# A change to a kernel

A Trainium2 kernel in Tile for eight cores. Each change is traced through the code before it is run; then its result is given, and at the end why.

## The inputs

From the reference program:

~~~python
D_MODEL = 1024
BATCH = 1
SEQ = 1024
DEPTH = 1
N_MLSTM_HEADS = 4
MLSTM_WIDTH = D_MODEL // 2
V_HEAD_DIM = MLSTM_WIDTH // N_MLSTM_HEADS
QK_HEAD_DIM = V_HEAD_DIM // 2
QK_WIDTH = N_MLSTM_HEADS * QK_HEAD_DIM
N_GATES = 4 * N_MLSTM_HEADS
CHUNK = 128
N_FOURIER_GROUPS = 4
FOURIER_WIDTH = D_MODEL - MLSTM_WIDTH
FOURIER_GROUP_DIM = FOURIER_WIDTH // N_FOURIER_GROUPS
MIX_WIDTH = MLSTM_WIDTH + FOURIER_WIDTH
IN_SPLITS = [QK_WIDTH, QK_WIDTH, MLSTM_WIDTH, MLSTM_WIDTH, FOURIER_WIDTH, N_GATES]
IN_COLS = sum(IN_SPLITS)
D_FF = 4 * D_MODEL
N_MOD = 6
ALPHA = (2 * DEPTH) ** 0.25
BETA = (8 * DEPTH) ** -0.25
LN_EPS = 1e-5
kernel_name = "hybrid_mlstm_fnet_deepnorm_adaln_block"
_first_inputs = setup_float32
_narrow_inputs = setup_float32
~~~

The reference program's inputs, by name, type and shape, before any split over the cores:

~~~text
x: bfloat16 [1, 1024, 1024]
c: bfloat16 [1, 1024]
w_ada: bfloat16 [1, 1024, 6144]
b_ada: bfloat16 [1, 6144]
w_in: bfloat16 [1, 1024, 2064]
b_gate: bfloat16 [1, 16]
mlstm_norm_w: bfloat16 [1, 512]
w_out: bfloat16 [1, 1024, 1024]
ln1_g: bfloat16 [1, 1024]
ln1_b: bfloat16 [1, 1024]
w_ff1: bfloat16 [1, 1024, 4096]
b_ff1: bfloat16 [1, 4096]
w_ff2: bfloat16 [1, 4096, 1024]
b_ff2: bfloat16 [1, 1024]
ln2_g: bfloat16 [1, 1024]
ln2_b: bfloat16 [1, 1024]
~~~

## The kernel

This version passes the check below. Parts that the changes do not touch are left out, as marked.

~~~python
import numpy as np
import ml_dtypes
import concourse.bass as bass
import concourse.tile as tile
from concourse import mybir
from concourse.libnrt import PhysicalAddress, get_dma_mask_from_physical, logical_to_physical_core_id
from concourse.kernels.custom_comms.operand import DstId, remote_transfer
F32 = mybir.dt.float32
BF = mybir.dt.bfloat16
ALU = mybir.AluOpType
ACT = mybir.ActivationFunctionType
AX = mybir.AxisListType
ALPHA = 2 ** 0.25
EPS = 1e-5
GROUP = [list(range(8))]
SHARE = {"fo": "P", "fq": "Sw", "rr": "wps", "x1p": "wp", "yy": "wp", "rx": "ln1_t", "h2": "xn", "x1": "qS", "tF": "ab", "pmf": "ab", "pmb": "wv", "tf": "ax"}
def input_shard_spec():
    all8 = ("core_a", "core_b", "hbm")
    return {
        "x": (None, all8, None),
        "w_ff1": (None, None, "hbm"),
        "b_ff1": (None, "hbm"),
        "w_ff2": (None, "hbm", None),
    }
# ... lines 25 to 37 left out
def _peer(phys):
    return phys ^ 1
def _send(cc, arm, dst_phys, src, dst, sem):
    pa = PhysicalAddress.from_phys(dst_phys)
    mask = get_dma_mask_from_physical(arm.pa.phys, dst_phys)
    cc.remote_dma_fused([remote_transfer(
        dst_ids=[DstId(rid=pa.rid, pnc=pa.pnc)], dma_engine_mask=mask,
        remote_sem=sem.sem, src=src, dst=dst)])
    return bin(mask).count("1")
def _swap(tc, cc, src, dst, sem):
    n = 0
    for arm in tc.SwitchCoreId([mybir.EngineType.Pool], n=256):
        n = _send(cc, arm, _peer(arm.pa.phys), src, dst, sem)
    trig = cc.last_trigger
    cc.wait_inc(sem, n, acquire=[dst])
    return trig
def _join(tc, cc, pairs, sem):
    n = 0
    for arm in tc.SwitchCoreId([mybir.EngineType.Pool], n=256):
        h = arm.logical % 2
        n = 0
        for src, dst in pairs:
            for phys in (_peer(arm.pa.phys), arm.pa.phys):
                n += _send(cc, arm, phys, src, dst(h), sem)
    cc.wait_inc(sem, n, acquire=[dst(h) for _, dst in pairs for h in (0, 1)])
def kernel(tc, ins, outs):
    nc = tc.nc
    V, S, G, T = nc.vector, nc.scalar, nc.gpsimd, nc.tensor
# ... lines 66 to 89 left out
    def after(later, earlier):
        tc.add_manual_dep(later.ins, earlier.ins.name, mybir.DependencyInfo(
            mybir.DependencyClass.Sync, mybir.DependencyReason.DATA), reason="order")
    with tc.tile_pool(name="sb", bufs=1) as sb, \
            tc.tile_pool(name="ps", bufs=8, space=bass.MemoryType.PSUM) as pp, \
            tc.manual_schedule(engines={mybir.EngineType.PE, mybir.EngineType.DVE, mybir.EngineType.Activation}):
        def bank(shape=(128, 512), dt=F32):
            return pp.tile(list(shape), dt, name="bank", tag="b")
        def st(shape, dt, name):
            return sb.tile(list(shape), dt, name=name, tag=SHARE.get(name, name))
# ... lines 100 to 106 left out
        w2t = st([128, 16, 1024], BF, "w2t")
# ... lines 108 to 168 left out
        G.tensor_copy(out=selE[0:64, :, 0:64], in_=idt[0:64, 384:392].unsqueeze(2).broadcast_to([64, 8, 64]))
        G.tensor_copy(out=selE[64:128, :, 64:128], in_=idt[64:128, 392:400].unsqueeze(2).broadcast_to([64, 8, 64]))
        def warm(n):
            wb = bank()
            for _ in range(n):
                T.matmul(wb[:], lhsT=wz[:, 0:128], rhs=wz[:], start=True, stop=True)
        def ln_stats(src, name):
            stt = st([128, 2, 6], F32, name + "_st")
            mv = st([128, 2], F32, name + "_mv")
            rs = st([128, 1], F32, name + "_rs")
            V.bn_stats(out=stt[:, 0], in_=src[:, 0:512])
            V.bn_stats(out=stt[:, 1], in_=src[:, 512:1024])
            V.bn_aggr(out=mv[:], in_=stt[:])
            S.activation(out=rs[:], in_=mv[:, 1:2], func=ACT.Ln, bias=epst[:])
            S.activation(out=rs[:], in_=rs[:], func=ACT.Exp, scale=-0.5)
            return mv, rs
        ce = st([128, 8], F32, "ce")
        S.activation(out=ce[:], in_=cvec[:], func=ACT.Exp, scale=-1.0)
        mv, rs = ln_stats(xs, "lnx")
        V.tensor_scalar(out=ce[:], in0=ce[:], scalar1=1.0, scalar2=None, op0=ALU.add)
        V.reciprocal(out=ce[:], in_=ce[:])
        cact = st([128, 8], BF, "cact")
        V.tensor_tensor(out=cact[:], in0=ce[:], in1=cvec[:], op=ALU.mult)
        xn = st([128, 1024], BF, "xn")
        V.tensor_scalar(out=xn[:], in0=xs[:], scalar1=mv[:, 0:1], scalar2=rs[:], op0=ALU.subtract, op1=ALU.mult)
        def gemv(w, b, n, pm, ms):
            for m in ms:
                for k in range(8):
                    T.matmul(pm[:, m:m + 1], lhsT=w[:, k, m * 128:(m + 1) * 128], rhs=cact[:, k:k + 1], start=(k == 0), stop=False)
                T.matmul(pm[:, m:m + 1], lhsT=b[0:1, m * 128:(m + 1) * 128], rhs=one1[:, 0:1], start=False, stop=True)
        hown = st([128, 8, 128], BF, "hown")
        warm(2)
        cf = st([128, 5, 128], F32, "cf")
        V.tensor_copy(out=cf[:, 0:3], in_=idt[:, 0:384].rearrange("p (a b) -> p a b", a=3))
        bigm = st([128, 2, 128], BF, "bigm")
        V.tensor_scalar(out=bigm[:], in0=cf[:, 1:3], scalar1=-30000.0, scalar2=30000.0, op0=ALU.mult, op1=ALU.add)
        for hf in range(2):
# ... lines 206 to 209 left out
            if hf == 0:
                S.copy(out=hown[:, 0:4], in_=pt[:])
            else:
                V.tensor_copy(out=hown[:, 4:8], in_=pt[:])
        pm1 = bank((128, 2))
        gemv(wadaA, badaA, 2, pm1, (0, 1))
        modm = st([128, 2], F32, "modm")
        V.tensor_copy(out=modm[:], in_=pm1[:])
        V.memset(cf[:, 3], 1.0)
        V.tensor_copy(out=cf[:, 4], in_=idt[:, 127::-1])
        idf, triF, triB, ones, flip = [cf[:, i, :] for i in range(5)]
        negm = st([64, 16], F32, "negm")
        V.tensor_copy(out=negm[:], in_=idt[0:64, 400:416])
        selM = st([128, 2, 8], F32, "selM")
        G.tensor_copy(out=selM[:, 0], in_=selE[:, :, 0])
        G.tensor_copy(out=selM[:, 1], in_=selE[:, :, 64])
        def mask(d):
            Mb = bank((128, 4, 128))
            T.matmul(Mb[:], lhsT=idb, rhs=bigm[:, d, :].unsqueeze(1).broadcast_to([128, 4, 128]), start=True, stop=False, skip_group_check=True)
            return Mb
        masks = {(0, 0): mask(0), (1, 1): mask(1)}
        warm(3)
        hall = [w1t[:, i, :].rearrange("p (b c) -> p b c", c=256) for i in range(4)]
        gall = st([128, 8, 16], F32, "gall")
# ... lines 234 to 236 left out
        def scale_wp(k):
            V.tensor_scalar(out=wps[:, k], in0=wp[:, k], scalar1=sc1[:, k:k + 1], scalar2=None, op0=ALU.mult)
        with tc.collective(replica_groups=GROUP, shared_outs=[h_[:] for h_ in hall] + [modA[:], gall[:]], sems=6) as cc:
            def send_h(i):
                return cc.remote_dma_broadcast_einops(hall[i][:], hown[:, 2 * i:2 * i + 2].rearrange("p k s -> p (k s)"), remote_sem=cc.sems[2 + i], repeat="R p f -> S p R f")
            i0 = cc.remote_dma_broadcast_einops(modA[:], modm[:], remote_sem=cc.sems[0], repeat="R p f -> S p R f")
            ih = [send_h(0), send_h(1)]
            cc.wait_inc(cc.sems[0], i0, acquire=[modA[:]])
            mA = modA[:].rearrange("p r m -> p (r m)")
            V.tensor_scalar(out=sc1[:], in0=mA[:, 8:16], scalar1=1.0, scalar2=None, op0=ALU.add)
            w16s = st([128, 8, 16], BF, "w16s")
            V.tensor_tensor(out=w16s[:], in0=w16[:], in1=sc1[:].unsqueeze(2).broadcast_to([128, 8, 16]), op=ALU.mult)
            V.tensor_copy(out=shb[:], in_=mA[:, 0:8])
            pg = bank((128, 16))
            for k in range(8):
                T.matmul(pg[:], lhsT=shb[:, k:k + 1].broadcast_to([128, 128]), rhs=w16[:, k, :], start=(k == 0), stop=False)
            for k in range(8):
                T.matmul(pg[:], lhsT=hown[:, k, :], rhs=w16s[:, k, :], start=False, stop=(k == 7))
            pb = bank((128, 128))
            for k in range(8):
# ... lines 257 to 266 left out
            scale_wp(1)
            V.tensor_tensor(out=gown[:], in0=pg[:], in1=bg16[:], op=ALU.add)
            for k in range(2, 8):
                scale_wp(k)
# ... lines 271 to 286 left out
        def proj(k, what="qv"):
            hv = hall[k // 2][:].rearrange("p r (k s) -> p r k s", k=2)
            if "q" in what:
                T.matmul(qk[:], lhsT=wps[:, k, 128:256], rhs=hv[:, bass.ds(halfp * 4, 4), k % 2, :], start=(k == 0), stop=(k == 7))
            if "v" in what:
                for b in range(8):
                    T.matmul(vz[b // 4][:, b % 4, :], lhsT=hv[:, b, k % 2, :], rhs=wps[:, k, 0:128], start=(k == 0 and b % 4 == 0), stop=(k == 7), skip_group_check=True)
# ... lines 294 to 296 left out
        V.tensor_copy(out=gates[:].rearrange("p d g (c o) -> p c (d g) o", o=1),
                      in_=gall[:].rearrange("p c (g h) -> p c g h", h=4)[:, :, :, bass.ds(headv, 1)])
# ... lines 299 to 301 left out
        V.scalar_tensor_tensor(out=af[:], in0=fgate, scalar=-1.0, in1=fgate, op0=ALU.mult, op1=ALU.max)
        S.activation(out=af[:], in_=af[:], func=ACT.Exp, scale=-1.0)
        S.activation(out=af[:], in_=af[:], func=ACT.Ln, bias=1.0)
        lf = st([128, 2, 8], F32, "lf")
        V.scalar_tensor_tensor(out=lf[:], in0=fgate, scalar=0.0, in1=af[:], op0=ALU.min, op1=ALU.subtract)
        onesv = cf[:, 3, 0:7]
        V.tensor_tensor_scan(out=px[:, 0, 1:8], data0=onesv, data1=lf[:, 0, 0:7], initial=0.0, op0=ALU.mult, op1=ALU.add)
        V.tensor_tensor_scan(out=px[:, 1, 6::-1], data0=onesv, data1=lf[:, 1, 7:0:-1], initial=0.0, op0=ALU.mult, op1=ALU.add)
# ... lines 310 to 315 left out
        V.tensor_copy(out=Fs[:], in_=Fp[:])
        a4 = a2[:, 0:144].rearrange("p (d x) -> p d x", x=72)[:, :, 0:64].rearrange("p d (b e) -> p d b e", e=32)[:, :, :, 0:8]
        V.tensor_tensor(out=a4, in0=igate.unsqueeze(2).broadcast_to([128, 2, 2, 8]), in1=Fs[:].unsqueeze(2).broadcast_to([128, 2, 2, 8]), op=ALU.subtract)
        At = bank((64, 128))
        T.matmul(At[:], lhsT=a2[:, 0:64], rhs=idf, start=True, stop=False)
# ... lines 321 to 325 left out
        ko = st([64, 512], BF, "ko")
        S.activation(out=ko[:], in_=qk[64:128, :], func=ACT.Identity, bias=bqk[64:128, 0:1])
        S.activation(out=qo[:], in_=qk[0:64, :], func=ACT.Identity, bias=bqk[0:64, 1:2], scale=0.125)
        Ml = st([64, 128], F32, "Ml")
        V.tensor_tensor_scan(out=Ml[:], data0=At[:], data1=zer[:], initial=0.0, op0=ALU.max, op1=ALU.max)
        dg = st([16, 16], F32, "dg")
        V.tensor_scalar(out=dg[:], in0=idf[0:16, 0:16], scalar1=Ml[0:16, 127:128], scalar2=None, op0=ALU.mult)
        Xp = bank((64, 16))
        T.matmul(Xp[:], lhsT=ones[0:16, 0:64], rhs=dg[:], start=True, stop=True)
        V.tensor_tensor(out=xm[:, 0:16], in0=Xp[:], in1=negm[:], op=ALU.add)
        pmx = st([64, 1], F32, "pmx")
        V.tensor_reduce(out=pmx[:], in_=xm[:], axis=AX.X, op=ALU.max)
        dgp = st([16, 16], F32, "dgp")
        V.tensor_scalar(out=dgp[:], in0=idf[0:16, 0:16], scalar1=pmx[0:16], scalar2=None, op0=ALU.mult)
        Md = st([64, 128], F32, "Md")
        DD = st([128, 128], BF, "DD")
        V.tensor_scalar(out=Md[:], in0=Ml[:], scalar1=pmx[:], scalar2=pmx[:], op0=ALU.max, op1=ALU.subtract)
        V.tensor_copy(out=DD[0:64], in_=Md[:])
        V.tensor_tensor(out=DD[32:64], in0=Md[32:64], in1=DD[32:64], op=ALU.subtract)
        V.tensor_copy(out=DD[64:128], in_=DD[0:64, ::-1])
        proj(3, "v")
# ... lines 347 to 349 left out
        exb = st([128, 2, 8], F32, "exb")
        V.tensor_tensor(out=exb[:], in0=a4[:, :, 0, :], in1=pmb[:].rearrange("p (d c) -> p d c", d=2), op=ALU.subtract)
        proj(5, "v")
        qT = st([128, 1024], BF, "qT")
# ... lines 354 to 358 left out
        S.copy(out=Atc[:], in_=At[:])
        nA = st([64, 128], F32, "nA")
        LA = st([128, 128], BF, "LA")
        qev = S.activation(out=nA[:], in_=Atc[:], func=ACT.Identity, bias=pmx[:], scale=-1.0)
        S.activation(out=LA[0:64], in_=Atc[:], func=ACT.Identity, bias=pmx[:], scale=-1.0)
        for d_ in (
                nc.sync.dma_start(out=dft[:], in_=d_t[:, :].rearrange("p (a b c) -> p a b c", a=4, b=2)),
                nc.sync.dma_start(out=cdw[:], in_=d_cd[:, :].rearrange("p (a b c) -> p a b c", a=2, b=2)),
                nc.sync.dma_start(out=wo[:, 4:8], in_=win_k[:, 4:8, 1024:1536])):
            after(d_, qev)
        V.tensor_scalar(out=Mx[0:32], in0=Ml[0:32], scalar1=pmx[0:32], scalar2=None, op0=ALU.max)
        dg2 = st([16, 2, 16], F32, "dg2")
        V.tensor_scalar(out=dg2[:, 0], in0=idf[0:16, 0:16], scalar1=Mx[0:16, 127:128], scalar2=None, op0=ALU.mult)
        V.tensor_scalar(out=dg2[:, 1], in0=idf[0:16, 0:16], scalar1=Md[0:16, 127:128], scalar2=-1.0, op0=ALU.mult, op1=ALU.mult)
        V.tensor_copy(out=Mx[64:96], in_=Mx[0:32, ::-1])
        P = st([128, 2, 8, 128], BF, "P")
        eS = st([128, 1024], BF, "eS")
        qS = st([128, 1024], BF, "qS")
        def build_P(hf, d, full=False):
            Mb = masks.pop((hf, d)) if (hf, d) in masks else mask(d)
            if full:
                T.matmul(Mb[:], lhsT=LA[:], rhs=selE[:, 4 * hf:4 * hf + 4, 64 * d:64 * d + 1].broadcast_to([128, 4, 128]), start=False, stop=False, skip_group_check=True)
            for q in range(4):
                T.matmul(Mb[:, q, :], lhsT=selE[:, 4 * hf + q, 64 * d:64 * d + 1].broadcast_to([128, 128]), rhs=DD[:], start=False, stop=(q == 3), skip_group_check=True)
            if full:
                S.activation(out=P[:, d, 4 * hf:4 * hf + 4], in_=Mb[:], func=ACT.Exp, scale=-1.0)
            else:
                for q in range(4):
                    S.activation(out=P[:, d, 4 * hf + q], in_=Mb[:, q], func=ACT.Exp, scale=-1.0, bias=exb[:, d, 4 * hf + q:4 * hf + q + 1])
        def build_eS(hf):
            eb = bank((128, 4, 128))
            for q in range(4):
                T.matmul(eb[:, q, :], lhsT=selE[:, 4 * hf + q, :], rhs=DD[:], start=True, stop=True)
            S.activation(out=eS[:, 512 * hf:512 * hf + 512], in_=eb[:].rearrange("p a b -> p (a b)"), func=ACT.Exp, scale=-1.0)
        proj(6, "v")
        build_P(0, 0)
        V.tensor_tensor(out=LA[32:64], in0=nA[32:64], in1=LA[32:64], op=ALU.subtract)
        V.tensor_copy(out=LA[64:128], in_=LA[0:64, ::-1])
        xp = bank((128, 3, 16))
# ... lines 398 to 400 left out
        ex = st([128, 3, 16], F32, "ex")
        V.tensor_tensor(out=ex[:, 0].rearrange("p (d c) -> p d c", d=2), in0=a4[:, :, 0, :], in1=xp[:, 0, :].rearrange("p (d c) -> p d c", d=2), op=ALU.subtract)
        V.tensor_copy(out=ex[:, 1], in_=xp[:, 1])
        V.scalar_tensor_tensor(out=ex[:, 2], in0=Fs[:].rearrange("p d c -> p (d c)"), scalar=-1.0, in1=xp[:, 2], op0=ALU.mult, op1=ALU.subtract)
        S.activation(out=ex[:], in_=ex[:], func=ACT.Exp)
        exs = ex[:].rearrange("p w (d c) -> p w d c", d=2)
        build_P(1, 1)
        zp = st([128, 2, 4, 64], BF, "zp")
        for g in range(2):
            sl = slice(4 * g, 4 * g + 4)
            V.tensor_tensor(out=vaug[:, sl, 0:64], in0=vz[g][:, :, 0:64], in1=browB[:].unsqueeze(1).broadcast_to([128, 4, 64]), op=ALU.add)
        zs = st([128, 8, 64], BF, "zs")
# ... lines 413 to 416 left out
        G.tensor_tensor(out=zp[:, 0], in0=zs[:, 0:4], in1=zs[:, 4:8], op=ALU.add)
        G.tensor_tensor(out=zp[:, 1], in0=zs[:, 0:4], in1=zs[:, 4:8], op=ALU.subtract)
        ax = st([128, 1024], F32, "ax")
        with tc.collective(replica_groups=GROUP, shared_outs=[abr[:], hr[:], modG[:]], sems=3) as cc:
# ... lines 421 to 431 left out
            for hf in range(2):
                sp = bank((128, 4, 128))
                for q in range(4):
                    cs = slice((4 * hf + q) * 128, (4 * hf + q) * 128 + 128)
                    T.matmul(sp[:, q, :], lhsT=kT[:, cs], rhs=qT[0:64, cs], start=True, stop=True)
                S.copy(out=Ssb[:, 4 * hf:4 * hf + 4], in_=sp[:])
# ... lines 438 to 455 left out
            for k in range(4):
                for i, o in enumerate((Es, Os)):
                    T.matmul(o, lhsT=zp[:, i, k, :], rhs=dft[:, k, i, :], start=(k == 0), stop=(k == 3))
            def v4(ap):
                return ap.rearrange("p (r t) -> p r t", t=64)
            S.copy(out=ab[:, 0:4, 0, 0, :], in_=v4(Es[:, 0:256]))
            S.copy(out=ab[:, 4:8, 0, 0, :], in_=v4(Es[:, 256:0:-1]))
            S.activation(out=ab[:, 0, 0, 0, 0:1], in_=Es[:, 0:1], func=ACT.Identity, bias=bqk[0:64, 2:3])
            modb = st([128, 16], BF, "modb")
            cc.wait_inc(cc.sems[2], i3, acquire=[modG[:]])
# ... lines 466 to 471 left out
            C = st([128, 7, 65], F32, "C")
# ... lines 473 to 476 left out
            def mod_row(n0):
                gbs = []
                for hf in range(2):
                    gb = bank((128, 4, 128))
                    for q in range(4):
                        n = n0 + 4 * hf + q
                        T.matmul(gb[:, q, :], lhsT=modb[:, n:n + 1].broadcast_to([128, 128]), rhs=idb, start=True, stop=True)
                    gbs.append(gb)
                return gbs
            def mod_out(dst, gbs):
                for hf, gb in enumerate(gbs):
                    S.activation(out=dst[:, 512 * hf:512 * hf + 512], in_=gb[:].rearrange("p a b -> p (a b)"), func=ACT.Identity, bias=1.0)
            def weigh(hf, d, eng):
                eng.tensor_tensor(out=Sw[:, d, 4 * hf:4 * hf + 4], in0=Ssb[:, 4 * hf:4 * hf + 4], in1=P[:, d, 4 * hf:4 * hf + 4], op=ALU.mult)
            weigh(0, 0, V)
            c0 = V.tensor_copy(out=C[:, 0], in_=kv[:, 0])
            after(G.tensor_scalar(out=ax[:], in0=xs[:], scalar1=ALPHA, scalar2=None, op0=ALU.mult), c0)
            for d_ in (
                    nc.sync.dma_start(out=wout[:, 4:8], in_=wos[:, 4:8]),
# ... lines 496 to 510 left out
            def gate_o(op_, ks_):
                for k in ks_:
                    T.matmul(op_[:], lhsT=hmo[:, k, :], rhs=wo[:, k, :], start=(k == 0), stop=(k == 7))
# ... lines 514 to 516 left out
            def num(pairs):
                nb = [bank((128, 4, 65)) for _ in pairs]
                for q in range(4):
                    for (hf, d), b_ in zip(pairs, nb):
                        ch = 4 * hf + q
                        T.matmul(b_[:, q, :], lhsT=Sw[:, d, ch, :], rhs=vaug[:, ch, :], start=True, stop=(ch == 7 * d))
                    for (hf, d), b_ in zip(pairs, nb):
                        ch = 4 * hf + q
                        j = (ch - 1) if d == 0 else (6 - ch)
                        if j >= 0:
                            T.matmul(b_[:, q, :], lhsT=qS[64 * d:64 * d + 64, ch * 128:ch * 128 + 128], rhs=Cb[64 * d:64 * d + 64, j, :], start=False, stop=True)
                return nb
            def div(nm):
                for hf in range(2):
                    sl = slice(4 * hf, 4 * hf + 4)
                    for d in range(2):
                        dp = nm[hf, d][:, :, 64:65]
                        V.scalar_tensor_tensor(out=den[:, sl, d:d + 1], in0=dp, scalar=-1.0, in1=flv[:, sl, d:d + 1], op0=ALU.mult, op1=ALU.max)
                for hf in range(2):
                    sl = slice(4 * hf, 4 * hf + 4)
                    for d in range(2):
                        V.tensor_tensor(out=den[:, sl, d:d + 1], in0=nm[hf, d][:, :, 64:65], in1=den[:, sl, d:d + 1], op=ALU.max)
                V.reciprocal(out=den[:], in_=den[:])
                for hf in range(2):
                    sl = slice(4 * hf, 4 * hf + 4)
                    for d in range(2):
                        V.tensor_tensor(out=hd[:, sl, d], in0=nm[hf, d][:, :, 0:64], in1=den[:, sl, d].unsqueeze(2).broadcast_to([128, 4, 64]), op=ALU.mult)
                return V.tensor_tensor(out=hs_[:], in0=hd[:, :, 0], in1=hd[:, :, 1], op=ALU.add)
            def scale_wout(k, eng):
                return eng.tensor_tensor(out=wout[:, k], in0=wout[:, k], in1=g1b[:], op=ALU.mult)
            i1 = cc.remote_dma_broadcast_einops(abr[:], ab[:].rearrange("p r a w t -> p r (a w t)"), remote_sem=cc.sems[0], rearrange="R P S F -> S P R F")
            trig_ab = cc.last_trigger
# ... lines 549 to 560 left out
            eg = st([128, 512], F32, "eg")
            S.activation(out=eg[:], in_=op_[:], func=ACT.Exp, scale=-1.0)
            hs_done = div(nm)
            cc.wait_inc(cc.sems[0], i1, acquire=[abr[:]])
            i2 = cc.remote_dma_broadcast_einops(hr[:], hs_[:], remote_sem=cc.sems[1], rearrange="R P S F -> S P R F")
            trig_h = cc.last_trigger
            k0 = scale_wout(0, V)
            V.tensor_scalar(out=eg[:], in0=eg[:], scalar1=1e18, scalar2=None, op0=ALU.min)
            scale_wout(1, V)
            for k in (3, 2):
# ... lines 571 to 580 left out
        def load_w1(i, dep):
            after(nc.sync.dma_start(out=w1t[:, :, 512 * i:512 * i + 512], in_=w1s[:, :, 512 * i:512 * i + 512]), dep)
# ... lines 583 to 591 left out
        S.copy(out=yT[:, 4:8], in_=fp[:].rearrange("p g t w -> p g (t w)"))
        sg = st([128, 512], BF, "sg")
        S.activation(out=eg[:], in_=eg[:], func=ACT.Ln, bias=1.0)
        S.activation(out=sg[:], in_=eg[:], func=ACT.Exp, scale=-1.0)
        mf = [bank(), bank()]
        for k in range(4, 8):
            for hf in range(2):
                T.matmul(mf[hf][:], lhsT=yT[:, k, :], rhs=wout[:, k, 512 * hf:512 * hf + 512], start=(k == 4), stop=(k == 7))
        tF = st([128, 1024], F32, "tF")
        def fourier(hf):
            hs = slice(512 * hf, 512 * hf + 512)
            V.tensor_tensor(out=tF[:, hs], in0=mf[hf][:], in1=g1b[:, hs], op=ALU.mult)
        hrv = hr[:].rearrange("p (h j) e -> p h (j e)", j=2)
        hst = st([128, 4, 6], F32, "hst")
        hmv = st([128, 4, 2], F32, "hmv")
        hrs = st([128, 4], F32, "hrs")
        yn = st([128, 4, 128], BF, "yn")
        for h in range(4):
            V.bn_stats(out=hst[:, h], in_=hrv[:, h])
        for h in range(4):
            V.bn_aggr(out=hmv[:, h], in_=hst[:, h])
        S.activation(out=hrs[:].unsqueeze(2), in_=hmv[:, :, 1:2], func=ACT.Ln, bias=epst[:])
        S.activation(out=hrs[:], in_=hrs[:], func=ACT.Exp, scale=-0.5)
        gate = st([128, 512], BF, "gate")
        V.tensor_tensor(out=gate[:], in0=sg[:], in1=rows["mlstm_norm_w"][:], op=ALU.mult)
        hnb = st([128, 4], F32, "hnb")
        V.scalar_tensor_tensor(out=hnb[:].unsqueeze(2), in0=hmv[:, :, 0:1], scalar=-1.0, in1=hrs[:].unsqueeze(2), op0=ALU.mult, op1=ALU.mult)
        for h in range(4):
            if h < 2:
                V.tensor_scalar(out=yn[:, h], in0=hrv[:, h], scalar1=hmv[:, h, 0:1], scalar2=hrs[:, h:h + 1], op0=ALU.subtract, op1=ALU.mult)
            else:
                S.activation(out=yn[:, h], in_=hrv[:, h], func=ACT.Identity, scale=hrs[:, h:h + 1], bias=hnb[:, h:h + 1])
        fourier(0)
        V.tensor_tensor(out=yn[:], in0=yn[:], in1=gate[:].rearrange("p (h e) -> p h e", h=4), op=ALU.mult)
        warm(4)
        yp = bank((128, 4, 128), BF)
        for h in range(4):
            T.transpose(yp[:, h, :], yn[:, h, :], idb)
        fourier(1)
        XP = [slice(0, 384), slice(384, 768), slice(768, 1024)]
        for p in XP:
            G.tensor_tensor(out=ax[:, p], in0=ax[:, p], in1=tF[:, p], op=ALU.add)
        V.tensor_copy(out=yT[:, 0:4], in_=yp[:])
        mx = [bank(), bank(), bank()]
        x1p = st([128, 1024], F32, "x1p")
        def stat_tiles(name):
            return st([128, 3], F32, name + "_s"), st([128, 2], F32, name + "_q"), st([128, 6], F32, name + "_c")
        junk = st([128, 640], BF, "junk")
        def squares(src, bias, out_):
            S.activation(out=junk[:, 0:src.shape[1]], in_=src, func=ACT.Square, bias=bias, accum_out=out_)
        def rsqrt(c, q_):
            S.activation(out=c[:, 5:6], in_=q_, func=ACT.Ln, scale=1.0 / 1024, bias=c[:, 4:5])
            S.activation(out=c[:, 5:6], in_=c[:, 5:6], func=ACT.Exp, scale=-0.5)
        def minus_mean(c, s_):
            V.tensor_scalar(out=c[:, 1:2], in0=c[:, 3:4], scalar1=s_[:, 2:3], scalar2=-1.0 / 1024, op0=ALU.add, op1=ALU.mult)
        as_, aq, ac = stat_tiles("sa")
        bs_, bq, bc = stat_tiles("sc")
        ah, bh = st([128, 1], F32, "sa_h"), st([128, 1], F32, "sc_h")
        for i, p in enumerate(XP):
            w = p.stop - p.start
            for k in (0, 1, 3, 2):
                T.matmul(mx[i][:, 0:w], lhsT=yT[:, k, :], rhs=wout[:, k, p], start=(k == 0), stop=(k == 2))
            V.scalar_tensor_tensor(out=x1p[:, p], in0=ax[:, p], scalar=1.0, in1=mx[i][:, 0:w], op0=ALU.mult, op1=ALU.add, accum_out=as_[:, i:i + 1])
            if i == 0:
                V.tensor_scalar(out=ah[:], in0=as_[:, 0:1], scalar1=-1.0 / 384, scalar2=None, op0=ALU.mult)
                squares(x1p[:, p], ah[:], aq[:, 0:1])
            elif i == 1:
                V.tensor_tensor(out=ac[:, 3:4], in0=as_[:, 0:1], in1=as_[:, 1:2], op=ALU.add)
        minus_mean(ac, as_)
        squares(x1p[:, 384:1024], ac[:, 1:2], aq[:, 1:2])
        x1 = st([128, 1024], BF, "x1")
        t1 = st([128, 1024], F32, "ln1_t")
        lg = rows["ln1_g"]
        pg = slice(0, 256)
        G.tensor_tensor(out=t1[:, pg], in0=x1p[:, pg], in1=lg[:, pg], op=ALU.mult)
        def centre(p):
            V.scalar_tensor_tensor(out=t1[:, p], in0=x1p[:, p], scalar=ac[:, 1:2], in1=lg[:, p], op0=ALU.add, op1=ALU.mult)
        V.tensor_scalar(out=ac[:, 0:1], in0=aq[:, 0:1], scalar1=1024 * EPS, scalar2=1.0 / 1024, op0=ALU.add, op1=ALU.mult)
        V.tensor_scalar(out=ac[:, 2:3], in0=ac[:, 1:2], scalar1=ah[:], scalar2=(384 / 1024) ** 0.5, op0=ALU.subtract, op1=ALU.mult)
        centre(slice(256, 640))
        V.scalar_tensor_tensor(out=ac[:, 4:5], in0=ac[:, 2:3], scalar=ac[:, 2:3], in1=ac[:, 0:1], op0=ALU.mult, op1=ALU.add)
        centre(slice(640, 1024))
        rsqrt(ac, aq[:, 1:2])
        mg = st([128, 256], F32, "mg")
        G.tensor_scalar(out=mg[:], in0=lg[:, pg], scalar1=ac[:, 1:2], scalar2=None, op0=ALU.mult)
        G.tensor_tensor(out=t1[:, pg], in0=t1[:, pg], in1=mg[:], op=ALU.add)
        pm2 = bank((128, 3))
        gemv(wadaB, badaB, 3, pm2, (0, 1, 2))
        modm2 = st([128, 3], F32, "modm2")
        mev = V.tensor_copy(out=modm2[:], in_=pm2[:])
        with tc.collective(replica_groups=GROUP, shared_outs=[modB[:]], sems=1, alternate_barrier_sems=True) as cc:
            i3 = cc.remote_dma_broadcast_einops(modB[:], modm2[:], remote_sem=cc.sems[0], repeat="R p f -> S p R f")
            load_w1(2, mev)
            cc.wait_inc(cc.sems[0], i3, acquire=[modB[:]])
        mB = modB[:].rearrange("p r m -> p (r m)")
        sh2 = mB[:, 0:8]
        sc2 = st([128, 8], F32, "sc2")
        G.tensor_scalar(out=sc2[:], in0=mB[:, 8:16], scalar1=1.0, scalar2=None, op0=ALU.add)
        G.tensor_copy(out=modb[:, 8:16], in_=mB[:, 16:24])
        warm(14)
        b1p = bank((128, 16), BF)
        T.transpose(b1p[:], b1r[:], idt[0:16, 0:16])
        b1f = st([128, 16], F32, "b1f")
        g2p = mod_row(8)
        warm(3)
        for i, p in enumerate((slice(512, 640), slice(640, 1024), slice(0, 512))):
            x1_done = V.scalar_tensor_tensor(out=x1[:, p], in0=t1[:, p], scalar=ac[:, 5:6], in1=rows["ln1_b"][:, p], op0=ALU.mult, op1=ALU.add, accum_out=bs_[:, i:i + 1])
            if i == 0:
                G.tensor_scalar(out=bh[:], in0=bs_[:, 0:1], scalar1=-1.0 / 128, scalar2=None, op0=ALU.mult)
            elif i == 1:
                G.tensor_tensor(out=bc[:, 3:4], in0=bs_[:, 0:1], in1=bs_[:, 1:2], op=ALU.add)
                squares(x1[:, 512:1024], bh[:], bq[:, 0:1])
            else:
                squares(x1[:, p], bh[:], bq[:, 1:2])
        minus_mean(bc, bs_)
        V.tensor_scalar(out=bc[:, 0:1], in0=bq[:, 0:1], scalar1=1024 * EPS, scalar2=1.0 / 1024, op0=ALU.add, op1=ALU.mult)
        V.tensor_scalar(out=bc[:, 2:3], in0=bc[:, 1:2], scalar1=bh[:], scalar2=None, op0=ALU.subtract)
        V.tensor_scalar(out=bc[:, 3:4], in0=bh[:], scalar1=bc[:, 1:2], scalar2=None, op0=ALU.subtract)
        V.scalar_tensor_tensor(out=bc[:, 4:5], in0=bc[:, 2:3], scalar=bc[:, 3:4], in1=bc[:, 0:1], op0=ALU.mult, op1=ALU.add)
        rsqrt(bc, bq[:, 1:2])
        load_w1(3, x1_done)
        h2 = st([128, 1024], BF, "h2")
        for hf in range(2):
            V.tensor_scalar(out=h2[:, 512 * hf:512 * hf + 512], in0=x1[:, 512 * hf:512 * hf + 512], scalar1=bc[:, 1:2], scalar2=bc[:, 5:6], op0=ALU.add, op1=ALU.mult)
        h2T = st([128, 8, 128], BF, "h2T")
        via_v = (0, 2, 4, 6, 7)
        slot = {0: (0, 0), 1: (1, 0), 2: (2, 0), 3: (3, 0), 4: (4, 0), 6: (4, 1), 7: (4, 2), 5: (3, 1)}
        tps = [bank((128, n, 128), BF) for n in (1, 1, 1, 2, 3)]
        for k in range(8):
            T.transpose(tps[slot[k][0]][:, slot[k][1], :], h2[:, k * 128:(k + 1) * 128], idb)
        for k in range(8):
            src = tps[slot[k][0]][:, slot[k][1], :]
            if k in via_v:
                h2_done = V.tensor_scalar(out=h2T[:, k], in0=src, scalar1=sc2[:, k:k + 1], scalar2=sh2[:, k:k + 1], op0=ALU.mult, op1=ALU.add)
            else:
                S.activation(out=h2T[:, k], in_=src, func=ACT.Identity, scale=sc2[:, k:k + 1], bias=sh2[:, k:k + 1])
        S.copy(out=b1f[:], in_=b1p[:])
        mod_out(g2b, g2p)
        h2P = st([128, 8, 128], BF, "h2P")
        with tc.collective(replica_groups=GROUP, shared_outs=[h2P[:]], sems=1, alternate_barrier_sems=True) as cc:
            _swap(tc, cc, h2T[:].rearrange("p k s -> p (k s)"), h2P[:].rearrange("p k s -> p (k s)"), cc.sems[0])
        pmf = st([128, 2, 3, 128], F32, "pmf")
        pmb = st([128, 2, 3, 128], BF, "pmb")
        for h in range(2):
            V.tensor_tensor(out=pmf[:, 0, 0, 64 * h:64 * h + 64], in0=idf[:, 0:64], in1=idf[:, 64:128], op=ALU.add)
        V.tensor_tensor(out=pmf[:, 1, 0, 0:32], in0=pmf[:, 0, 0, 0:32], in1=pmf[:, 0, 0, 32:64], op=ALU.add)
        for h in range(1, 4):
            pm_done = V.tensor_copy(out=pmf[:, 1, 0, 32 * h:32 * h + 32], in_=pmf[:, 1, 0, 0:32])
        for t, w_ in ((0, 512), (1, 256)):
            V.tensor_scalar(out=pmf[:, t, 1], in0=pmf[:, t, 0], scalar1=-0.5 / 1024, scalar2=None, op0=ALU.mult)
            V.scalar_tensor_tensor(out=pmf[:, t, 2], in0=idf, scalar=0.5 / w_, in1=pmf[:, t, 1], op0=ALU.mult, op1=ALU.add)
            V.tensor_scalar(out=pmf[:, t, 1], in0=pmf[:, t, 0], scalar1=1.0 / 1024, scalar2=None, op0=ALU.mult)
        V.tensor_copy(out=pmb[:], in_=pmf[:])
        for i in range(4):
            after(nc.sync.dma_start(out=w2t[:, 4 * i:4 * i + 4], in_=w2s[:, 4 * i:4 * i + 4]), pm_done)
            if i == 3:
                after(nc.sync.dma_start(out=rows["b_ff2"][:], in_=ins["b_ff2"][:, :].broadcast_to([128, 1024])), pm_done)
        for nm in ("ln2_g", "ln2_b"):
            for h in range(2):
                after(nc.sync.dma_start(out=rows[nm][64 * h:64 * h + 64], in_=ins[nm][:, 512 * h:512 * h + 512].broadcast_to([64, 512])), pm_done)
            for h in range(4):
                after(nc.sync.dma_start(out=rows[nm + "q"][32 * h:32 * h + 32], in_=ins[nm][:, 256 * h:256 * h + 256].broadcast_to([32, 256])), pm_done)
        def scale_w2(ks_, eng):
            for k in ks_:
                eng.tensor_tensor(out=w2t[:, k], in0=w2t[:, k], in1=g2b[:], op=ALU.mult)
        def ff1(hsrc, name, act, per_group):
            r = st([128, 16, 128], BF, name)
            for q4 in range(4):
                fb = bank((128, 4, 128))
                for q, k in ([(q, k) for k in range(8) for q in range(4)] if q4 == 0 else [(q, k) for q in range(4) for k in range(8)]):
                    qq = 4 * q4 + q
                    st_ = (k == 0 and q == 0) if q4 == 0 else (k == 0)
                    T.matmul(fb[:, q, :], lhsT=w1t[:, k, qq * 128:qq * 128 + 128], rhs=hsrc[:, k, :], start=st_, stop=(k == 7), skip_group_check=(q4 == 0))
                for q in range(4):
                    qq = 4 * q4 + q
                    if q4 in act:
                        S.activation(out=r[:, qq], in_=fb[:, q], func=ACT.Relu, bias=b1f[:, qq:qq + 1])
                    else:
                        V.tensor_scalar(out=r[:, qq], in0=fb[:, q], scalar1=b1f[:, qq:qq + 1], scalar2=0.0, op0=ALU.add, op1=ALU.max)
                V.tensor_tensor(out=r[:, 4 * q4:4 * q4 + 4], in0=r[:, 4 * q4:4 * q4 + 4], in1=r[:, 4 * q4:4 * q4 + 4], op=ALU.mult)
                per_group(q4)
            return r
        scale_w2((3, 7, 11, 15), G)
        rr = st([128, 1024], F32, "rr")
        G.tensor_tensor(out=rr[:], in0=g2b[:], in1=rows["b_ff2"][:], op=ALU.mult)
        early, late = {3: (0, 1, 2)}, {0: (4, 5, 6), 1: (8, 9, 10), 3: (12, 13, 14)}
        fo = ff1(h2T, "fo", (0, 2), lambda q: scale_w2(early.get(q, ()), V))
        fq = ff1(h2P, "fq", (1, 3), lambda q: scale_w2(late.get(q, ()), V))
        rx = st([128, 2, 512], F32, "rx")
        def fill_rx(r0, n, out_):
            w = 8 * n
            for h in range(128 // n):
                V.scalar_tensor_tensor(out=out_[n * h:n * h + n], in0=x1[r0:r0 + n, w * h:w * h + w], scalar=ALPHA, in1=rr[r0:r0 + n, w * h:w * h + w], op0=ALU.mult, op1=ALU.add)
        fill_rx(0, 64, rx[:, 0])
        fill_rx(64, 32, rx[:, 1, 0:256])
        def ff2(r, r0, n, yb, step=None):
            w = 8 * n
            for k in range(16):
                for h in range(128 // n):
                    T.matmul(yb[n * h:n * h + n], lhsT=r[:, k, r0:r0 + n], rhs=w2t[:, k, w * h:w * h + w], start=(k == 0), stop=(k == 15))
                if step is not None:
                    step(k)
        snd = st([128, 2, 512], BF, "snd")
        rcv = st([128, 2, 512], BF, "rcv")
        yy = st([128, 2, 512], F32, "yy")
        fin = st([128, 2, 512], BF, "fin")
        lc = st([128, 3, 8], F32, "lc")
        lcb = st([128, 3, 4], BF, "lcb")
        junk = st([128, 512], BF, "fjunk")
        tf = st([128, 2, 512], F32, "tf")
        class Last:
            def __init__(self, t):
                self.n = 64 if t == 0 else 32
                self.w = 8 * self.n
                cs = slice(0, 512) if t == 0 else slice(256 * t - 256, 256 * t)
                self.yy, self.rx, self.tf, self.fin = [a[:, min(t, 1), cs] for a in (yy, rx, tf, fin)]
                self.c = lc[:, t]
                self.g, self.b = [rows[nm + ("" if t == 0 else "q")] for nm in ("ln2_g", "ln2_b")]
                self.mats = (pmf if t == 2 else pmb)[:, min(t, 1)]
                self.parts = 1 if t == 2 else 2
                self.cb = lcb[:, t]
                self.sc = 0.5 / self.w ** 0.5
            def rows(self, yb):
                c = self.c
                V.scalar_tensor_tensor(out=self.yy, in0=yb, scalar=1.0, in1=self.rx, op0=ALU.mult, op1=ALU.add, accum_out=c[:, 0:1])
                V.tensor_scalar(out=c[:, 1:2], in0=c[:, 0:1], scalar1=-self.sc / self.w, scalar2=None, op0=ALU.mult)
                S.activation(out=junk[:, 0:self.w], in_=self.yy, func=ACT.Square, scale=self.sc, bias=c[:, 1:2], accum_out=c[:, 2:3])
                self.split(0, 0)
            def split(self, i, o):
                if self.parts == 2:
                    V.tensor_copy(out=self.cb[:, o:o + 1], in_=self.c[:, i:i + 1])
                    V.tensor_tensor(out=self.cb[:, o + 1:o + 2], in0=self.c[:, i:i + 1], in1=self.cb[:, o:o + 1], op=ALU.subtract)
            def joined(self, out_, mat, i, o):
                for n in range(self.parts):
                    T.matmul(out_, lhsT=self.mats[:, mat, :], rhs=self.c[:, i:i + 1] if self.parts == 1 else self.cb[:, o + n:o + n + 1], start=(n == 0), stop=(n == self.parts - 1))
            def means(self):
                c = self.c
                mp = bank((128, 2))
                for i in range(2):
                    self.joined(mp[:, i:i + 1], 1 + i, 0, 0)
                V.tensor_copy(out=c[:, 3:5], in_=mp[:])
                V.scalar_tensor_tensor(out=c[:, 5:6], in0=c[:, 4:5], scalar=c[:, 4:5], in1=c[:, 2:3], op0=ALU.mult, op1=ALU.add)
                self.split(5, 2)
                V.scalar_tensor_tensor(out=self.tf, in0=self.yy, scalar=c[:, 3:4], in1=self.g[:], op0=ALU.subtract, op1=ALU.mult)
            def finish(self):
                c = self.c
                vp = bank((128, 1))
                self.joined(vp[:], 0, 5, 2)
                S.activation(out=c[:, 6:7], in_=vp[:], func=ACT.Ln, bias=epst[:], scale=self.w / 256.0)
                S.activation(out=c[:, 7:8], in_=c[:, 6:7], func=ACT.Exp, scale=-0.5)
            def result(self):
                c = self.c
                V.scalar_tensor_tensor(out=self.fin, in0=self.tf, scalar=c[:, 7:8], in1=self.b[:], op0=ALU.mult, op1=ALU.add)
# ... lines 845 to 848 left out
        def arms(tc_, n=256):
            for arm in tc_.SwitchCoreId([mybir.EngineType.Pool], n=n):
                rank = arm.logical % 8
                base = arm.logical - rank
                yield arm, rank, (lambda r, base=base, arm=arm: logical_to_physical_core_id(base + r, arm.node_id_4 & 1, trn_type="TRN2"))
        def bits(phys, r):
            return bin(get_dma_mask_from_physical(phys(r), phys(0))).count("1")
        with tc.collective(replica_groups=GROUP, shared_outs=[rcv[:], fA[:], fB[:], fC[:]], sems=8, alternate_barrier_sems=True) as cc:
            def collect(last, dst, sems, local=None):
                n, w = last.n, last.w
                per = 128 // n
                for arm, rank, phys in arms(tc):
                    mask = get_dma_mask_from_physical(arm.pa.phys, phys(0))
                    on = [i for i in range(16) if mask >> i & 1]
                    pa = PhysicalAddress.from_phys(phys(0))
                    p0 = n * (rank % per)
                    cc.remote_dma_fused([remote_transfer(
                        dst_ids=[DstId(rid=pa.rid, pnc=pa.pnc)], dma_engine_mask=sum(1 << i for i in on[h::per]), remote_sem=sems[rank // 4 % len(sems)].sem,
                        src=last.fin[n * h:n * h + n], dst=dst[p0:p0 + n, rank // per, w * h:w * h + w]) for h in range(per)], **({} if local is None else {'local_sem': local}))
            def receive(last, dst, sems):
                per = 128 // last.n
                for arm, rank, phys in arms(tc):
                    if rank == 0:
                        for g in range(2):
                            m = 4 // per
                            cc.wait_inc(sems[g], sum(bits(phys, r) for r in range(4 * g, 4 * g + 4)), acquire=[dst[:, m * g:m * g + m]])
            def step(k):
                if k == 7:
                    la.means()
# ... lines 878 to 886 left out
            yq = bank((128, 2, 256))
            ff2(fq, 64, 32, yq[:, 0], step)
            ff2(fq, 96, 32, yq[:, 1], lambda k: la.finish() if k == 1 else None)
            la.result()
            S.copy(out=snd[:, 1], in_=yq[:].rearrange("p a b -> p (a b)"))
            collect(la, fA, cc.sems[2:3], cc.sems[7])
            _swap(tc, cc, snd[:, 1], rcv[:, 1], cc.sems[1])
            for arm, rank, phys in arms(tc):
                cc.wait_inc(cc.sems[7], bin(get_dma_mask_from_physical(arm.pa.phys, phys(0))).count("1"), acquire_for_writing=[la.fin], block_collective=True)
                if rank == 0:
                    cc.wait_inc(cc.sems[2], sum(bits(phys, r) for r in range(8)), acquire=[fA[:]])
            yb = [bank((128, 256)), bank((128, 256))]
            ff2(fo, 64, 32, yb[0])
            def join(t, l_):
                V.tensor_tensor(out=l_.rx, in0=l_.rx, in1=rcv[:, 1, 256 * t:256 * t + 256], op=ALU.add)
            def step_b(k):
                if k == 6:
                    lb.means()
                if k == 13:
                    lb.finish()
            join(0, lb)
            lb.rows(yb[0][:])
            join(1, lc_)
            ff2(fo, 96, 32, yb[1], step_b)
            lc_.rows(yb[1][:])
            lb.result()
            collect(lb, fB, cc.sems[3:5])
# ... lines 914 to 919 left out
        for g in range(4):
            nc.sync.dma_start(out=outv[0:64, 2 * g:2 * g + 2].rearrange("t r c -> r t c"), in_=fA[:, g])
        for r0, f in ((64, fB), (96, fC)):
            for g in range(2):
                (nc.sync, nc.scalar)[g].dma_start(out=outv[r0:r0 + 32, 4 * g:4 * g + 4].rearrange("t r c -> r t c"), in_=f[:, g])
~~~

## The check

Each version is built for the chip and then run in the instruction-level simulator with its race detector on. The run must end, and the outputs must be finite and agree with the reference within bounds. A version can fail by a data race, a semaphore race, a deadlock, NaN or inf, wrong values, a read of memory that it has not written, or a refusal by the build. The simulator fills memory that was never written with NaN and refuses most reads of bytes that still belong to an earlier tile. Tile gives a tile its slot at its first write; tiles of one tag take their slots in the order in which the code first writes them, while other ready work may be reordered; a deadlock over slots is found when the kernel is built. The race detector takes semaphore waits and drains, with what follows from them, as order. Queue order serves between TensorE's matmuls and transposes, except in the row-tile case below; on another engine it does not order a compute instruction's write after an earlier compute instruction's read, whatever the distance. It also counts as data races, when nothing orders them, two engines on one PSUM bank and 32-partition quadrant, reads included; two matmuls from different row tiles of one tiling mode into one bank and quadrant; and two Pool instructions in which different Q7 cores both read or both write the same 16 partitions, the cores being counted from each operand's start partition. A wait on an engine's compute instruction covers its earlier compute instructions. Most reads of SBUF or PSUM bytes last written under another tensor's name are refused, padding included.

## Change 1, to the kernel above

~~~diff
--- before.py
+++ after.py
@@ -635,12 +635,12 @@
         mx = [bank(), bank(), bank()]
         x1p = st([128, 1024], F32, "x1p")
         def stat_tiles(name):
-            return st([128, 3], F32, name + "_s"), st([128, 2], F32, name + "_q"), st([128, 6], F32, name + "_c")
+            return st([128, 3], F32, name + "_s"), st([128, 3], F32, name + "_q"), st([128, 6], F32, name + "_c")
         junk = st([128, 640], BF, "junk")
-        def squares(src, bias, out_):
-            S.activation(out=junk[:, 0:src.shape[1]], in_=src, func=ACT.Square, bias=bias, accum_out=out_)
-        def rsqrt(c, q_):
-            S.activation(out=c[:, 5:6], in_=q_, func=ACT.Ln, scale=1.0 / 1024, bias=c[:, 4:5])
+        def squares(src, bias, out_, scale=1.0):
+            S.activation(out=junk[:, 0:src.shape[1]], in_=src, func=ACT.Square, scale=scale, bias=bias, accum_out=out_)
+        def rsqrt(c, q_, scale):
+            S.activation(out=c[:, 5:6], in_=q_, func=ACT.Ln, scale=scale, bias=c[:, 4:5])
             S.activation(out=c[:, 5:6], in_=c[:, 5:6], func=ACT.Exp, scale=-0.5)
         def minus_mean(c, s_):
             V.tensor_scalar(out=c[:, 1:2], in0=c[:, 3:4], scalar1=s_[:, 2:3], scalar2=-1.0 / 1024, op0=ALU.add, op1=ALU.mult)
@@ -653,26 +653,26 @@
                 T.matmul(mx[i][:, 0:w], lhsT=yT[:, k, :], rhs=wout[:, k, p], start=(k == 0), stop=(k == 2))
             V.scalar_tensor_tensor(out=x1p[:, p], in0=ax[:, p], scalar=1.0, in1=mx[i][:, 0:w], op0=ALU.mult, op1=ALU.add, accum_out=as_[:, i:i + 1])
             if i == 0:
-                V.tensor_scalar(out=ah[:], in0=as_[:, 0:1], scalar1=-1.0 / 384, scalar2=None, op0=ALU.mult)
-                squares(x1p[:, p], ah[:], aq[:, 0:1])
+                V.tensor_scalar(out=ah[:], in0=as_[:, 0:1], scalar1=-1.0 / (384 * 32), scalar2=None, op0=ALU.mult)
             elif i == 1:
                 V.tensor_tensor(out=ac[:, 3:4], in0=as_[:, 0:1], in1=as_[:, 1:2], op=ALU.add)
+            squares(x1p[:, p], ah[:], aq[:, i:i + 1], 1.0 / 32)
         minus_mean(ac, as_)
-        squares(x1p[:, 384:1024], ac[:, 1:2], aq[:, 1:2])
         x1 = st([128, 1024], BF, "x1")
         t1 = st([128, 1024], F32, "ln1_t")
         lg = rows["ln1_g"]
-        pg = slice(0, 256)
+        pg = slice(0, 384)
         G.tensor_tensor(out=t1[:, pg], in0=x1p[:, pg], in1=lg[:, pg], op=ALU.mult)
         def centre(p):
             V.scalar_tensor_tensor(out=t1[:, p], in0=x1p[:, p], scalar=ac[:, 1:2], in1=lg[:, p], op0=ALU.add, op1=ALU.mult)
-        V.tensor_scalar(out=ac[:, 0:1], in0=aq[:, 0:1], scalar1=1024 * EPS, scalar2=1.0 / 1024, op0=ALU.add, op1=ALU.mult)
-        V.tensor_scalar(out=ac[:, 2:3], in0=ac[:, 1:2], scalar1=ah[:], scalar2=(384 / 1024) ** 0.5, op0=ALU.subtract, op1=ALU.mult)
-        centre(slice(256, 640))
-        V.scalar_tensor_tensor(out=ac[:, 4:5], in0=ac[:, 2:3], scalar=ac[:, 2:3], in1=ac[:, 0:1], op0=ALU.mult, op1=ALU.add)
-        centre(slice(640, 1024))
-        rsqrt(ac, aq[:, 1:2])
-        mg = st([128, 256], F32, "mg")
+        V.tensor_scalar(out=ac[:, 2:3], in0=ah[:], scalar1=32.0, scalar2=ac[:, 1:2], op0=ALU.mult, op1=ALU.subtract)
+        V.tensor_scalar(out=ac[:, 3:4], in0=ah[:], scalar1=-32.0, scalar2=ac[:, 1:2], op0=ALU.mult, op1=ALU.add)
+        centre(slice(384, 512))
+        V.tensor_scalar(out=ac[:, 0:1], in0=aq[:, 0:1], scalar1=aq[:, 1:2], scalar2=EPS, op0=ALU.add, op1=ALU.add)
+        V.scalar_tensor_tensor(out=ac[:, 4:5], in0=ac[:, 2:3], scalar=ac[:, 3:4], in1=ac[:, 0:1], op0=ALU.mult, op1=ALU.add)
+        centre(slice(512, 1024))
+        rsqrt(ac, aq[:, 2:3], 1.0)
+        mg = st([128, 384], F32, "mg")
         G.tensor_scalar(out=mg[:], in0=lg[:, pg], scalar1=ac[:, 1:2], scalar2=None, op0=ALU.mult)
         G.tensor_tensor(out=t1[:, pg], in0=t1[:, pg], in1=mg[:], op=ALU.add)
         pm2 = bank((128, 3))
@@ -693,22 +693,15 @@
         T.transpose(b1p[:], b1r[:], idt[0:16, 0:16])
         b1f = st([128, 16], F32, "b1f")
         g2p = mod_row(8)
-        warm(3)
+        warm(2)
         for i, p in enumerate((slice(512, 640), slice(640, 1024), slice(0, 512))):
             x1_done = V.scalar_tensor_tensor(out=x1[:, p], in0=t1[:, p], scalar=ac[:, 5:6], in1=rows["ln1_b"][:, p], op0=ALU.mult, op1=ALU.add, accum_out=bs_[:, i:i + 1])
-            if i == 0:
-                G.tensor_scalar(out=bh[:], in0=bs_[:, 0:1], scalar1=-1.0 / 128, scalar2=None, op0=ALU.mult)
-            elif i == 1:
-                G.tensor_tensor(out=bc[:, 3:4], in0=bs_[:, 0:1], in1=bs_[:, 1:2], op=ALU.add)
+            if i == 1:
+                V.tensor_scalar(out=bh[:], in0=bs_[:, 0:1], scalar1=-1.0 / 128, scalar2=None, op0=ALU.mult)
+                V.tensor_tensor(out=bc[:, 3:4], in0=bs_[:, 0:1], in1=bs_[:, 1:2], op=ALU.add)
                 squares(x1[:, 512:1024], bh[:], bq[:, 0:1])
-            else:
+            elif i == 2:
                 squares(x1[:, p], bh[:], bq[:, 1:2])
-        minus_mean(bc, bs_)
-        V.tensor_scalar(out=bc[:, 0:1], in0=bq[:, 0:1], scalar1=1024 * EPS, scalar2=1.0 / 1024, op0=ALU.add, op1=ALU.mult)
-        V.tensor_scalar(out=bc[:, 2:3], in0=bc[:, 1:2], scalar1=bh[:], scalar2=None, op0=ALU.subtract)
-        V.tensor_scalar(out=bc[:, 3:4], in0=bh[:], scalar1=bc[:, 1:2], scalar2=None, op0=ALU.subtract)
-        V.scalar_tensor_tensor(out=bc[:, 4:5], in0=bc[:, 2:3], scalar=bc[:, 3:4], in1=bc[:, 0:1], op0=ALU.mult, op1=ALU.add)
-        rsqrt(bc, bq[:, 1:2])
         load_w1(3, x1_done)
         h2 = st([128, 1024], BF, "h2")
         for hf in range(2):
@@ -784,13 +777,14 @@
                 V.scalar_tensor_tensor(out=out_[n * h:n * h + n], in0=x1[r0:r0 + n, w * h:w * h + w], scalar=ALPHA, in1=rr[r0:r0 + n, w * h:w * h + w], op0=ALU.mult, op1=ALU.add)
         fill_rx(0, 64, rx[:, 0])
         fill_rx(64, 32, rx[:, 1, 0:256])
+        KS = list(range(14)) + [15, 14]
         def ff2(r, r0, n, yb, step=None):
             w = 8 * n
-            for k in range(16):
+            for i, k in enumerate(KS):
                 for h in range(128 // n):
-                    T.matmul(yb[n * h:n * h + n], lhsT=r[:, k, r0:r0 + n], rhs=w2t[:, k, w * h:w * h + w], start=(k == 0), stop=(k == 15))
+                    T.matmul(yb[n * h:n * h + n], lhsT=r[:, k, r0:r0 + n], rhs=w2t[:, k, w * h:w * h + w], start=(i == 0), stop=(i == 15))
                 if step is not None:
-                    step(k)
+                    step(i)
         snd = st([128, 2, 512], BF, "snd")
         rcv = st([128, 2, 512], BF, "rcv")
         yy = st([128, 2, 512], F32, "yy")
~~~

### Trace

1. The diff, in order.
 - `stat_tiles`: the `_q` tiles (tags `sa_q`, `sc_q`) grow from 2 to 3 fp32 columns.
 - `squares` takes a `scale`; `rsqrt` takes a `scale` in place of the fixed `1.0 / 1024`.
 - `XP` loop: `ah` becomes -mean/32 of the first 384 columns; `squares` runs in every trip into `aq[:, i:i + 1]`; the later joint square over 384:1024 goes.
 - First norm: `pg` becomes 0:384, `centre` covers 384:512 and 512:1024, the `ac` columns are computed differently, and `mg` grows to 384 columns.
 - `warm(3)` becomes `warm(2)`.
 - Second norm: `bh` and `bc[:, 3:4]` move from `G` to `V` in trip 1. Six lines after the loop are deleted: `minus_mean(bc, bs_)`, the four `V` lines on `bc`, and `rsqrt(bc, bq[:, 1:2])`.
 - `ff2`: k follows `KS`, with 15 before 14; `start`, `stop` and `step` follow the position i.

2. `stat_tiles`. The tiles grow by 4 bytes a partition each, and `mg` by 512. The full SBUF total cannot be formed because allocations are left out; the growth is small. `aq` now has three columns for i = 0, 1, 2, so every index is inside it.

3. `XP` loop, by hand. Trip 0: p = 0:384, w = 384. The matmuls fill `mx[0]`, `V` writes `x1p` and `as_[:, 0:1]`, then `ah = -as_/(384 * 32)`. `squares` computes (x/32 + ah)^2 = (x - a)^2/1024, a being the mean of the first 384, and writes `aq[:, 0:1]`. Trip 1: p = 384:768, `ac[:, 3:4]` gets the sum of the first two sums, and `aq[:, 1:2]` is written. Trip 2: p = 768:1024, w = 256, `aq[:, 2:3]`. `junk` holds 640 columns and at most 384 are used. The widths sum to 1024, so the three `aq` columns sum to E(x - a)^2. All operands are Tile tiles, so the V-to-S hand-over of `ah` gets its semaphore. Does any trip read `ah` before its write? No: trip 0 writes it ahead of its own `squares`.

4. The `ac` algebra. `minus_mean(ac, as_)` reads `ac[:, 3:4]` from trip 1 and `as_[:, 2:3]` from trip 2, and gives `ac[:, 1:2]` = -mean. Then `ac[:, 2:3]` = 32·ah - ac1 = mean - a, and `ac[:, 3:4]` = -32·ah + ac1 = a - mean. `minus_mean` has already consumed the old value of `ac[:, 3:4]`, and that write-after-read is tracked by Tile. `ac[:, 0:1]` = aq0 + aq1 + EPS. `ac[:, 4:5]` = (mean - a)(a - mean) + aq0 + aq1 + EPS. `rsqrt(ac, aq[:, 2:3], 1.0)` adds aq2 in the `Ln`, so the argument is var + EPS. The Trainium skill's page on VectorE allows an immediate or a [P, 1] operand as a scalar, and both pointers are fp32 SBUF columns. This part is right.

5. Column cover of `t1`. `G` writes 0:384 as x·g, then adds `mg` = g·(-mean). `centre` writes 384:512 and 512:1024. The union is 0:1024 with no gap, and `mg[:]` is exactly 384 wide. The three `x1` passes at 512:640, 640:1024 and 0:512 find every column written. The two `G` adds work on all 128 partitions from start 0, so each Q7 core stays on its own sixteen. Closed by those slices.

6. `warm(2)`. One `warm` call takes one bank whatever n is; it writes `wb`, which nobody reads. One matmul fewer removes no data and no wait.

7. Second norm, loop. Trip 0 writes `x1[:, 512:640]` and `bs_[:, 0:1]`. Trip 1 writes `x1[:, 640:1024]` and `bs_[:, 1:2]`, then `V` writes `bh` and `bc[:, 3:4]`, and `squares` writes `bq[:, 0:1]`. Trip 2 writes `x1[:, 0:512]` and `bs_[:, 2:3]`, and `squares` writes `bq[:, 1:2]`. `bh` is written before both of its readers. The loop by itself is sound.

8. What follows the loop? The context lines `load_w1(3, x1_done)` and `h2 = st(...)` stay, and the next line is unchanged: `V.tensor_scalar(out=h2[...], in0=x1[...], scalar1=bc[:, 1:2], scalar2=bc[:, 5:6], op0=ALU.add, op1=ALU.mult)`. Who writes `bc[:, 1:2]` and `bc[:, 5:6]`? In the old code `minus_mean(bc, bs_)` wrote column 1, and `rsqrt(bc, bq[:, 1:2])` wrote column 5. Both are deleted.

9. Could another printed line write them? `bc` comes from `as_, aq, ac = stat_tiles("sa")` and `bs_, bq, bc = stat_tiles("sc")`, tag `sc_c`, six columns. After the change its only writer is `V.tensor_tensor(out=bc[:, 3:4], ...)`. The six lines do not reappear in any added line: the hunk loses 12 lines and gains 5, from 22 to 15, as its header says. The stretch from the loop to `h2` is printed in full. The left-out lines do not lie between them, and lines before the `stat_tiles` calls cannot name `bc`.

10. Could the slot hold old data that merely gives wrong values? `SHARE` has no `sc_c` entry, so the tag is its own name in the `bufs=1` pool, and it shares a slot with no other printed tile. The bytes of columns 1 and 5 are therefore never written, and the simulator has filled them with NaN. The read occurs on every core and every schedule, in both trips hf = 0 and hf = 1. Were it let through, x1 + NaN would make all of `h2` NaN, and through `h2T`, `ff1` and `ff2` the outputs too.

11. `KS`. The order is 0 to 13, then 15, then 14. Position 0 is k = 0 with `start`, and position 15 is k = 14 with `stop`; each k appears once, so the sum is whole. `step(i)` still sees 0 to 15, so `k == 7` in `step`, 6 and 13 in `step_b`, and 1 in the lambda fire at the same positions. `w2t[:, 15]` is scaled by `scale_w2((3, 7, 11, 15), G)` and `w2t[:, 14]` by the late group 3, both traced before `ff2`, so Tile makes the matmuls wait. Part of the caller is left out, but every printed call fits.

12. Weighing. The first norm, the Pool slices and the reordered `ff2` all close. Nothing found ahead of the second norm stops the run. The deleted block leaves `bc[:, 1:2]` and `bc[:, 5:6]` with readers and no writer, which is certain on every schedule. The forecast is a failure at the `h2` line by a read of memory never written; NaN in the outputs is the same fault seen later, and ranks second.

Verdict before the run: it reads memory that it has not written, or goes out of bounds (chance of passing: 2 in 100).

### Result

The version read memory that it had not written, or went out of bounds.

~~~text
concourse.bass_interp.WorkerFailure: Worker process crashed during simulation: 1 (exit code 1), 2 (exit code 1), 3 (exit code 1), 4 (exit code 1), 5 (exit code 1), 7 (exit code 1), 8 (exit code 1)
Worker 1 raised RuntimeError: Attempt to read data for sbuf tensor sc_c_2366 (id: 123) accessed memory that's uninitialized
(The other workers' errors are in this exception's `raised`, and on stderr.)
~~~

## Trying a fix

Steps 8 to 10 found this fault: sc_c_2366 in Worker 1's error is the tile `bc`, whose columns 1:2 and 5:6 the `h2` lines read after the diff deleted `minus_mean(bc, bs_)` and the `rsqrt` call. The repair restores that block with `rsqrt`'s new third argument.

~~~diff
--- before.py
+++ after.py
@@ -703,4 +703,10 @@
             elif i == 2:
                 squares(x1[:, p], bh[:], bq[:, 1:2])
+        minus_mean(bc, bs_)
+        V.tensor_scalar(out=bc[:, 0:1], in0=bq[:, 0:1], scalar1=1024 * EPS, scalar2=1.0 / 1024, op0=ALU.add, op1=ALU.mult)
+        V.tensor_scalar(out=bc[:, 2:3], in0=bc[:, 1:2], scalar1=bh[:], scalar2=None, op0=ALU.subtract)
+        V.tensor_scalar(out=bc[:, 3:4], in0=bh[:], scalar1=bc[:, 1:2], scalar2=None, op0=ALU.subtract)
+        V.scalar_tensor_tensor(out=bc[:, 4:5], in0=bc[:, 2:3], scalar=bc[:, 3:4], in1=bc[:, 0:1], op0=ALU.mult, op1=ALU.add)
+        rsqrt(bc, bq[:, 1:2], 1.0 / 1024)
         load_w1(3, x1_done)
         h2 = st([128, 1024], BF, "h2")
~~~

Columns 0, 1, 2, 4 and 5 of `bc` regain writers before `h2`. The second norm's `squares` calls keep scale 1.0, so `bq` holds plain sums and 1.0 / 1024 gives the variance plus EPS. No tile or bank is added. The remaining risk is a later fault that the first one hid, in the `KS` order or at left-out callers of `ff2`; the printed callers fit, so a pass is likely. Chance of passing: 91 in 100.

The patched version passed the check.

The run confirms that the restored block closes the uninitialized read and that no second fault lay behind it for this check. It cures the fault without a new wait beyond the data dependences, and every other edit of the change stays. The first norm, the wider `pg`, `warm(2)` and `KS` passed only together, so none is proven alone. The patched version was not run on a chip.

## Why change 1 failed

The check refuses most reads of bytes that nothing wrote, this one among them, and it goes by bytes: the kept write to `bc[:, 3:4]` makes the tile live but covers no other column. Before the change, the two helper calls ahead of `h2` protected its reads.

A chip, on which this was not run, would be harmed too: it would normalise `x1` with whatever bytes the slot held, so the outputs would be wrong.

The trace in hindsight. Steps 8 and 9 decided it, and they hold: two columns kept their reader and lost their writers. Recounted: the hunk goes from 22 to 15 lines, 12 removed and 5 added, one of each being the `warm` line; the three slices 384, 384 and 256 sum to 1024; `KS` holds 16 values, 14 at the last position. One count in step 5 is false: it speaks of two `G` adds, but the printed Pool lines on `t1` and `mg` are two multiplies and one add. All three start at partition 0, so its conclusion stands.

The pass of the patched version settles, for this check, the doubts on the first norm, the wider `pg`, `warm(2)` and `KS`, taken together. Step 11 leaned on a partly left-out caller, which did not carry the verdict.

To carry over. When a change rewrites a chain of small statistics and deletes lines, list each column of the tile that a kept line still reads and name its remaining writer, since a write to another column of the same tile does not cover it.
